# A change to a kernel

A Trainium2 kernel in raw Bass. Each change is traced through the code before it is run; then its result is given, and at the end why.

## The inputs

From the reference program:

~~~python
D_MODEL = 1024
BATCH = 1
SEQ = 512
DEPTH = 2
CHUNK = 64
QBLK = 128
POOL_WIDTH = D_MODEL
POOL_GROUPS = 4
POOL_GROUP = POOL_WIDTH // POOL_GROUPS
POOL_WINDOWS = (2, 4, 8, 16)
DIFF_QK_DIM = 128
DIFF_V_DIM = 2 * DIFF_QK_DIM
DIFF_HEADS = D_MODEL // DIFF_V_DIM
DIFF_QK_WIDTH = DIFF_HEADS * 2 * DIFF_QK_DIM
DIFF_V_WIDTH = DIFF_HEADS * DIFF_V_DIM
ROT_DIM = DIFF_QK_DIM // 4
ROPE_THETA = 500000.0
N_BRANCHES = 2
IN_WIDTH = POOL_WIDTH + 2 * DIFF_QK_WIDTH + DIFF_V_WIDTH + N_BRANCHES * D_MODEL
FFN_HIDDEN = -(-8 * D_MODEL // (3 * 256)) * 256
NORM_EPS = 1e-6
HEAD_DIM = 64
BRANCH_WIDTH = D_MODEL
N_BRANCH = 3
SSM_INNER = BRANCH_WIDTH
SSM_HEAD_DIM = 64
SSM_HEADS = SSM_INNER // SSM_HEAD_DIM
SSM_GROUPS = 4
SSM_HEADS_PER_GROUP = SSM_HEADS // SSM_GROUPS
SSM_STATE = 128
SSM_CONV_DIM = SSM_INNER + 2 * SSM_GROUPS * SSM_STATE
CONV_WIDTH = 4
SSD_CHUNK = 128
SWA_HEADS = BRANCH_WIDTH // HEAD_DIM
SWA_KV_HEADS = 4
SWA_GROUP = SWA_HEADS // SWA_KV_HEADS
def setup_inputs(seed=0):
    out = dict(first_inputs(seed))
    for name, value in second_inputs(seed + 1).items():
        if name != "x":
            out[name + "_2"] = value
    return out
def setup_inputs(seed=0):
    import zlib
    import numpy as np
    out = dict(_drawn_inputs(seed))
    spreads = {}
    factors = {'q_norm_g': 5.807,
     'k_norm_g': 5.933,
     'lam_k2': 4.165,
     'subln_g': 4.354,
     'pool_scale': 4.314,
     'norm2_g': 2.721,
     'conv_b_2': 41.787,
     'sinks_2': 64.0,
     'gate_bias_2': 15.19,
     'norm_w_2': 3.75,
     'd_skip_2': 64.0,
     'ssm_norm_w_2': 5.798,
     'f_bias_2': 64.0}
    for name, (base, spread) in spreads.items():
        noise = np.random.default_rng([zlib.crc32(name.encode()), seed]).standard_normal(out[name].shape)
        drawn = base * np.exp(spread * noise) if base else spread * noise
        out[name] = __import__('jax').numpy.asarray(drawn.astype(out[name].dtype))
    for name, factor in factors.items():
        out[name] = (out[name] * factor).astype(out[name].dtype)
    return out
~~~

## The kernel

This version passes the check below. Parts that the changes do not touch are left out, as marked.

~~~python
import math
from contextlib import ExitStack
import numpy as np
import concourse.bass as bass
from concourse import mybir
F32 = mybir.dt.float32
F32R = mybir.dt.float32r
I32 = mybir.dt.int32
ALU = mybir.AluOpType
ACT = mybir.ActivationFunctionType
AX = mybir.AxisListType
P = 128
D = 1024
S = 512
DEPTH = 2
# ... lines 16 to 28 left out
NWAVES = DEPTH * (N1 + N2)
# ... lines 30 to 32 left out
C_ID, C_ONE, C_LAST, C_ICNT, C_SEL = 0, 128, 256, 384, 448
C_MT, C_WM1, C_WM2 = 464, 592, 1104
# ... lines 35 to 48 left out
SWA_WAVES = (("kv", 0), ("q", 0), ("gate", 0), ("kv", 1), ("q", 1), ("z", 0), ("kv", 2), ("q", 2), ("z", 1), ("gate", 1),
             ("kv", 3), ("q", 3), ("z", 2), ("gate", 2), ("z", 3), ("gate", 3))
SWA_HALVES = [(w, kind, g, h) for w, (kind, g) in enumerate(SWA_WAVES) if w >= 2 for h in range(1 if kind == "kv" else 2)]
SWA_FILL = ((2,), (3, 4), (5,), (6,), (7, 8), (9, 10), (11, 12), (13,), (14, 15), (16, 17), (18, 19), (20,), (21,), (22,), (23,), (24,))
SWA_FIRST = sum(kind != "kv" and h == 0 for _, kind, _, h in SWA_HALVES)
SWA_PAIRS = 4
SWA_STEPS = GROUPS * SWA_PAIRS
def swa_first(i):
    return sum(kind != "kv" and h == 0 for _, kind, _, h in SWA_HALVES[:i + 1])
def swa_drained(i):
    w, kind, _, h = SWA_HALVES[i]
# ... lines 60 to 70 left out
        self.engine, self.sem, self.apart, self.n, self.seen = engine, sem, apart, 0, 0
# ... lines 72 to 84 left out
def program(nc, weights, par1, par2, const, x_in, out, NWAVES=NWAVES):
    ctx = ExitStack()
    with ctx:
# ... lines 88 to 91 left out
        psum = ctx.enter_context(nc.psum_tensor("banks", [P, 8, S], F32))
        def bank(n, m=1):
# ... lines 94 to 102 left out
        cst = sb("cst", [P, C_MT])
# ... lines 104 to 112 left out
        ident = cst[:, C_ID:C_ID + P]
        ones = cst[:, C_ONE:C_ONE + P]
# ... lines 115 to 190 left out
        wave_done = sem("wave_done")
# ... lines 192 to 205 left out
        def _(sp):
            sp.dma_start(x[:, :, :], x_in).then_inc(s_x, 16)
            sp.dma_start(cst[:, :], const[:, 0:C_MT]).then_inc(s_const, 16)
            sp.dma_start(mask_in, const[:, C_MT:C_WM1]).then_inc(s_masks, 16)
# ... lines 210 to 221 left out
        def _(pool):
            PART = WAVE // 4
            def split_wave(p, n):
                pool.wait_ge(raw_full[p], 8 * (n - p) + 16)
                apart(pool)
                def high(c):
                    w = slice(c * PART, (c + 1) * PART)
                    pool.tensor_scalar(whi[p][:, w], raw[p][:, w], 1.0, 1.0, ALU.mult, ALU.mult).then_inc(s("hi_written"), 1)
                def low(c):
                    w = slice(c * PART, (c + 1) * PART)
                    pool.wait_ge(s("hi_written"), 4 * n + c + 1)
                    return pool.tensor_tensor(wlo[p][:, w], raw[p][:, w], whi[p][:, w].bitcast(F32), ALU.subtract)
                high(0)
                for c in range(4):
                    if c < 3:
                        high(c + 1)
                    ins = low(c)
                ins.then_inc(split, 1)
            for p in range(2):
                split_wave(p, p)
            with pool.Fori(1, NWAVES // 2) as j:
                for p in range(2):
                    pool.wait_ge(wave_done, 2 * j + p - 1)
                    split_wave(p, 2 * j + p)
        @block.tensor
        def _(pe):
            def start_wave(n, p, banks=True):
                pe.wait_ge(split, n + 1)
                if banks:
                    pe.wait_ge(drained[p], n - p + 2)
            def tile_product(dst, p, unit, hi, lo, ks, step=1, start=True, stop=True):
                for i, k in enumerate(ks):
                    w = slice((unit + i * step) * P, (unit + i * step + 1) * P)
                    last_k = i == len(ks) - 1
                    pe.matmul(dst, whi[p][:, w], hi[:, k, :], start=start and i == 0, stop=False)
                    pe.matmul(dst, whi[p][:, w], lo[:, k, :], start=False, stop=False)
                    mm = pe.matmul(dst, wlo[p][:, w], hi[:, k, :], start=False, stop=stop and last_k)
                return mm
            def wave_t(n, p, hi, lo, ready=None, first_bank=None, last_first=False):
                start_wave(n, p)
                first_bank = 2 * p if first_bank is None else first_bank
                if ready is None:
                    for f in range(2):
                        mm = tile_product(bank(first_bank + f), p, f * KT, hi, lo, range(KT))
                        if last_first and f == 0:
                            mm.then_inc(s("last_first"), 1)
                else:
                    for k in range(KT):
                        ready(k)
                        for f in range(2):
                            mm = tile_product(bank(first_bank + f), p, f * KT + k, hi, lo, [k],
                                              start=k == 0, stop=k == KT - 1)
                mm.then_inc(wave_done, 1)
            def filler(products):
                steps = [(dst, p, unit, k) for dst, p, unit in products for k in range(KT)]
                def fill(count):
                    for _ in range(count):
                        dst, p, unit, k = steps.pop(0)
                        mm = tile_product(dst, p, unit + k, xhi, xlo, [k], start=k == 0, stop=k == KT - 1)
                    return mm
                return fill
            def wave_s_blocks(p, blocks):
                for b in blocks:
                    dst = psum[:, 2 + b // 2, (b % 2) * 256:(b % 2) * 256 + 256]
                    t = slice(b * P, (b + 1) * P)
                    for k in range(KT):
                        w = slice(k * 256, (k + 1) * 256)
                        pe.matmul(dst, xhi[:, k, t], whi[p][:, w], start=k == 0, stop=False)
                        pe.matmul(dst, xlo[:, k, t], whi[p][:, w], start=False, stop=False)
                        mm = pe.matmul(dst, xhi[:, k, t], wlo[p][:, w], start=False, stop=k == KT - 1)
                return mm
            def column_sums(dst, src, tiles):
                for b in range(QB):
                    for i, t in enumerate(tiles):
                        mm = pe.matmul(dst[:, b:b + 1], src[:, t, b * P:(b + 1) * P], ones[:, 0:1],
                                       start=i == 0, stop=i == len(tiles) - 1)
                return mm
            def norm_sums(it, i, order):
                pe.wait_ge(s("norm_added"), 4 * it + i + 1)
                for b in range(QB):
                    mm = pe.matmul(psum[:, 4, b:b + 1], merged[:, order[i], b * P:(b + 1) * P], ones[:, 0:1],
# ... lines 303 to 311 stand in the diff
                        between(k // 3)
                    if k % 2 == 0:
                        pe.wait_ge(s(name), 4 * L + k // 2 + 1)
                for i in range(4):
# ... lines 316 to 321 stand in the diff
            pe.wait_ge(s_const, 16)
            for i in range(4):
# ... lines 324 to 330 stand in the diff
                start_wave(base + W_POOLW, 0, banks=False)
                for g in range(4):
                    pe.wait_ge(s("pooled"), 4 * L + g + 1)
                    if g >= 2:
                        pe.wait_ge(s("pool_read"), 4 * L + g - 1)
                    for f in range(2):
                        mm = tile_product(bank(4 + 2 * (g % 2) + f), 0, g * 4 + f * 2, yhi, ylo, (2 * g, 2 * g + 1))
                    mm.then_inc(s("pool_done"), 1)
                pe.wait_ge(s("pool_read"), 4 * L + 4)
                mm = pe.matmul(psum[:, 4, 0:2], ones, lamc[:, 0:2], start=True, stop=True)
                mm.then_inc(wave_done, 1)
                pe.wait_ge(s_setup, 2)
                def tail(it, step):
                    if step == 0:
                        pe.wait_ge(s("o_added"), it + 1)
                        column_sums(psum[:, 4, 0:QB], sq4, [0]).then_inc(s("o_sums"), 1)
                    else:
                        pe.wait_ge(s("o_diag"), it + 1)
                        pe.matmul(bank(5), ones, sq4[:, 2, :], start=True, stop=True).then_inc(s("o_spread"), 1)
                def outputs_read(it):
                    pe.wait_ge(s("o_out"), it)
                def head(h, first):
                    it = L * HEADS1 + h
                    n = base + 4 * h + W_HEAD
                    start_wave(n, 1)
                    if not first:
                        outputs_read(it)
                    tile_product(bank(2), 1, 0, xhi, xlo, range(KT))
                    if not first:
                        tail(it - 1, 0)
                    tile_product(bank(3), 1, KT, xhi, xlo, range(KT)).then_inc(wave_done, 1)
                    if not first:
                        tail(it - 1, 1)
                    wave_t(n + 1, 0, xhi, xlo)
                    start_wave(n + 2, 1)
                    wave_s_blocks(1, (0, 1))
                    pe.wait_ge(s("qk_out"), 2 * it + 2)
                    for t in range(4):
                        mm = column_sums(psum[:, 0, 4 * t:4 * t + 4], sq4, [t])
                    mm.then_inc(s("qk_sums"), 1)
                    wave_s_blocks(1, (2,))
                    pe.wait_ge(s("k_diag"), it + 1)
                    for t in range(2):
                        mm = pe.matmul(bank(t), ones, sq4[:, t, :], start=True, stop=True)
                    mm.then_inc(s("k_spread"), 1)
                    wave_s_blocks(1, (3,)).then_inc(wave_done, 1)
                    pe.wait_ge(s("k_ready"), it + 1)
                    def scores(u):
                        i, c = divmod(u, 2)
                        if u >= 3:
                            pe.wait_ge(s("probs1"), 8 * it + u - 2)
                        dst = psum[:, 4 + u % 3, 0:(i + 1) * P]
                        pe.matmul(dst, qk[:, c, i * P:(i + 1) * P], qk[:, 2 + c, 0:(i + 1) * P], start=True, stop=True)\
                          .then_inc(s("scores1"), 1)
                    def turn(i):
                        pe.wait_ge(s("weights1"), 4 * it + i + 1)
                        if i:
                            pe.wait_ge(s("turned_out1"), 4 * it + i)
                        for j in range(i + 1):
                            mm = pe.transpose(psum[:, 7, j * P:(j + 1) * P], pr[:, 0, j * P:(j + 1) * P], ident)
                        mm.then_inc(s("turned1"), 1)
                    fill = filler([(bank(0), 0, 0), (bank(1), 0, KT)])
                    for u in range(3):
                        scores(u)
                    start_wave(n + 3, 0)
                    fill(3)
                    turn(0)
                    scores(3)
                    scores(4)
                    fill(3)
                    turn(1)
                    scores(5)
                    scores(6)
                    fill(3)
                    turn(2)
                    scores(7)
                    fill(5)
                    turn(3)
                    fill(1)
                    pe.wait_ge(s("turned_out1"), 4 * it + 4)
                    for f in range(2):
                        for j in range(QB):
                            mm = pe.matmul(psum[:, 2 + f, j * P:S], vt[:, j, f * P:(f + 1) * P], at[:, j, j * P:S],
                                           start=j == 0, stop=j == QB - 1)
                    mm.then_inc(s("o_done"), 1)
                    fill(1).then_inc(wave_done, 1)
                head(0, True)
                with pe.Fori(1, HEADS1) as h:
# ... lines 419 to 425 stand in the diff
                    wave_t(base + 2 * j + W_FFN, 1, xhi, xlo)
                    wave_t(base + 2 * j + W_FFN + 1, 0, xhi, xlo)
                def down(i, p, k0, start=False, stop=False):
                    start_wave(base + W_DOWN + i, p, banks=False)
                    for f in (4, 5, 0, 1, 2, 3, 6, 7) if stop else (4, 5, 6, 7, 2, 3, 0, 1):
                        if start and f == 2:
                            pe.wait_ge(drained[1], base + W_DOWN + 1)
                        if start and f == 0:
                            pe.wait_ge(drained[0], base + W_DOWN + 3)
                        for k2 in range(2):
                            w = slice((k2 * KT + f) * P, (k2 * KT + f + 1) * P)
                            pe.matmul(bank(f), whi[p][:, w], hhi[:, k0 + k2, :], start=start and k2 == 0, stop=False)
                            pe.matmul(bank(f), whi[p][:, w], hlo[:, k0 + k2, :], start=False, stop=False)
                            mm = pe.matmul(bank(f), wlo[p][:, w], hhi[:, k0 + k2, :], start=False,
                                           stop=stop and k2 == 1)
                        if stop and f in (5, 1, 3):
                            mm.then_inc(s("down_pair"), 1)
                    mm.then_inc(wave_done, 1)
                down(0, 1, 2, start=True)
                pe.wait_ge(s("hidden"), FT * (L + 1))
                apart(pe)
                with pe.Fori(0, 4) as j:
                    down(2 * j + 1, 0, 4 * j + 4)
                    down(2 * j + 2, 1, 4 * j + 6)
# ... lines 450 to 459 stand in the diff
                        if p == 0:
                            normed(L + 2 * DEPTH)(k)
                        mm = tile_product(bank(2 * p), p, k, xhi, xlo, [k], start=k == 0, stop=k == KT - 1)
                    mm.then_inc(wave_done, 1)
                def head_columns():
                    pe.wait_ge(s("head_rows"), L + 1)
                    apart(pe)
                    for a in range(2):
                        for c in range(QB):
                            src = (ya[0:16, 0, :] if a == 0 else cbs[0:16, :])[:, c * P:(c + 1) * P]
                            mm = pe.transpose(psum[:, 4, (a * QB + c) * 16:(a * QB + c + 1) * 16], src, ident[0:16, 0:16])
                    mm.then_inc(s("head_cols"), 1)
                def chunk_sums():
                    pe.wait_ge(s("cols_out"), L + 1)
                    pe.matmul(psum[:, 5, 0:64], cst[:, C_LAST:C_LAST + P], cols[:, 1, :, :].rearrange("p c h -> p (c h)"),
                              start=True, stop=True).then_inc(s("chunk_sums"), 1)
                def ssm_tail(it, step):
                    if step == 0:
                        pe.wait_ge(s("ya_added"), it + 1)
                        column_sums(psum[:, 4, 0:QB], dm, [0]).then_inc(s("ya_sums"), 1)
                    else:
                        pe.wait_ge(s("ya_diag"), it + 1)
                        pe.matmul(bank(5), ones, cbs[:, :], start=True, stop=True).then_inc(s("ya_spread"), 1)
                def ssm(g, first):
                    it = L * GROUPS + g
                    n = base + 4 * g + W_SSM
                    start_wave(n, 0)
                    tile_product(bank(0), 0, 0, xhi, xlo, range(KT))
                    if not first:
                        ssm_tail(it - 1, 0)
                    tile_product(bank(1), 0, KT, xhi, xlo, range(KT)).then_inc(wave_done, 1)
                    if first:
                        head_columns()
                    else:
                        ssm_tail(it - 1, 1)
                    start_wave(n + 1, 1)
                    tile_product(bank(2), 1, 0, xhi, xlo, range(KT))
                    if first:
                        chunk_sums()
                    tile_product(bank(3), 1, KT, xhi, xlo, range(KT)).then_inc(wave_done, 1)
                    pe.wait_ge(s("ssm_ready"), it + 1)
                    start_wave(n + 2, 0)
                    tile_product(bank(0), 0, 0, xhi, xlo, range(KT))
                    fill = filler([(bank(1), 0, KT), (bank(2), 1, 0), (bank(3), 1, KT)])
                    for t in range(3):
                        if t:
                            mm = fill((3, 5)[t - 1])
                        if t == 2:
                            mm.then_inc(wave_done, 1)
                        pe.wait_ge(s("conv"), 4 * it + t + 1)
                        for c in range(QB):
                            mm = pe.transpose(psum[:, 7 - t, c * P:(c + 1) * P], cv[:, t, c * P:(c + 1) * P], ident)
                        mm.then_inc(s("ssm_turned"), 1)
                    pe.wait_ge(s("conv"), 4 * it + 4)
                    for c in range(QB):
                        mm = pe.matmul(psum[:, 4, c * P:(c + 1) * P], cv[:, 2, c * P:(c + 1) * P], cv[:, 3, c * P:(c + 1) * P],
                                       start=True, stop=True)
                    mm.then_inc(s("ssm_turned"), 1)
                    start_wave(n + 3, 1)
                    fill(2)
                    pe.wait_ge(s("ssm_evac"), 2 * it + 2)
                    for t in range(2):
                        mm = pe.matmul(bank(4 + t), selp[:, t * P:(t + 1) * P], cum[:, 0, :], start=True, stop=True)
                    mm.then_inc(s("decay_rows"), 1)
                    pe.wait_ge(s("xdt"), it + 1)
                    for c in range(3):
                        mm = pe.matmul(psum[:, 6 + c // 2, (c % 2) * 256:(c % 2) * 256 + 256], btok[:, c, :], xd2[:, c, :],
                                       start=True, stop=True)
                    mm.then_inc(s("states"), 1)
                    def rows(r):
                        if r == 0:
                            pe.wait_ge(s("decay_out"), it + 1)
                        if r >= 2:
                            pe.wait_ge(s("seg_read"), 4 * it + r - 1)
                        pe.matmul(bank(4 + r % 2), sel[:, r, :], cum[:, 0, :], start=True, stop=False)
                        for c in range(QB):
                            mm = pe.matmul(psum[:, 4 + r % 2, c * P:(c + 1) * P], identr[:, :], seg_mask[:, :],
                                           start=False, stop=c == QB - 1)
                        mm.then_inc(s("seg"), 1)
                    def within(r):
# ... lines 540 to 582 left out
                def swa_turn_v(g):
                    pe.wait_ge(s("swa_kv"), L * GROUPS + g + 1)
                    for b in range(QB):
                        mm = pe.matmul(psum[:, 7, b * 64:(b + 1) * 64], swa_kv[64:128, b, :],
                                       cst[64:128, C_ID + 64:C_ID + 128], start=True, stop=True)
                    mm.then_inc(s("swa_v"), 1)
                def swa_fill(i, first, last):
                    w, kind, _, half = SWA_HALVES[i]
                    n, p, dst = swa + w, w % 2, bank(3 - i % 2)
                    if first == 0:
# ... lines 593 to 596 left out
                        elif i > 1:
                            q, count = swa_drained(i - 2)
                            pe.wait_ge(drained[q], swa + count)
# ... lines 600 to 690 left out
                wave_t(fox + 1, 1, xhi, xlo, first_bank=0)
                start_wave(fox + 2, 0)
                wave_s_blocks(0, range(QB)).then_inc(wave_done, 1)
                def fox_scores(k):
                    g, m = divmod(k, PAIRS)
                    if m == 0:
                        pe.wait_ge(drained[1], fox + 4 * g + 4)
                        pe.wait_ge(drained[0], fox + 4 * g + 4)
                        pe.wait_ge(s("fox_ready"), L * GROUPS + g + 1)
                    if k:
                        pe.wait_ge(s("fox_probs"), 2 * STEPS * L + 2 * k - 1)
                    r, i = fox_unit(2 * k)
                    w = (i + 1) * P
                    q = fox_q[g % 2]
                    for h in range(2):
                        o = 64 * h
                        pe.matmul(psum[:, 4 + (2 * k + h) % 3, 0:w], q[o:o + 64, r // 2, i * P:w],
                                  q[o:o + 64, 2 + r // 2, 0:w], start=True, stop=False)
                    for h in range(2):
                        pe.matmul(psum[:, 4 + (2 * k + h) % 3, 0:w], sel[:, r + h, :], cum[:, 1, 0:w],
                                  start=False, stop=True).then_inc(s("fox_scores"), 1)
                def fox_turn(u):
                    pe.wait_ge(s("fox_weights"), 2 * STEPS * L + u + 1)
                    if u:
                        pe.wait_ge(s("fox_pt"), 2 * STEPS * L + u)
                    for j in range(fox_unit(u)[1] + 1):
                        mm = pe.transpose(psum[:, 7, j * P:(j + 1) * P], pr2[:, u % 2, j * P:(j + 1) * P], ident)
                    mm.then_inc(s("fox_turned"), 1)
                def fox_output(k):
                    g, m = divmod(k, PAIRS)
                    r, i = fox_unit(2 * k)
                    if m == 0:
                        pe.wait_ge(s("fox_read"), L * GROUPS + g + 1)
                        pe.wait_ge(drained[0], fox + 4 * g + 6)
                    pe.wait_ge(s("fox_pt"), 2 * STEPS * L + 2 * k + 2)
                    for j in range(i + 1):
                        for h in range(2):
                            mm = pe.matmul(psum[64 * h:64 * h + 64, r // 2, i * P:(i + 1) * P],
                                           fox_v[g % 2][:, j, (r + h) * 64:(r + h + 1) * 64],
                                           pt2[:, (2 * k + h) % 4, j * P:(j + 1) * P], start=j == 0, stop=j == i)
                    mm.then_inc(s("fox_outputs"), 1)
                def half_wave(w, half, tokens):
                    n, p = fox + 3 + w, (w + 1) % 2
                    def fill(first, last):
                        if first == 0:
                            if half == 0:
                                start_wave(n, p, banks=False)
                            pe.wait_ge(drained[1 - p], n + p + half + 1)
                        for k in range(first, last):
                            if tokens:
                                b = 2 * half + k // 4
                                t, dst = slice(b * P, (b + 1) * P), psum[:, 2 + half, (b % 2) * 256:(b % 2) * 256 + 256]
                                for k2 in (2 * (k % 4), 2 * (k % 4) + 1):
                                    c = slice(k2 * 256, (k2 + 1) * 256)
                                    pe.matmul(dst, xhi[:, k2, t], whi[p][:, c], start=k2 == 0, stop=False)
                                    pe.matmul(dst, xlo[:, k2, t], whi[p][:, c], start=False, stop=False)
                                    mm = pe.matmul(dst, xhi[:, k2, t], wlo[p][:, c], start=False, stop=k2 == KT - 1)
                            else:
                                mm = tile_product(bank(2 + half), p, half * KT + k, xhi, xlo, [k], start=k == 0, stop=k == KT - 1)
                        if last == KT:
                            mm.then_inc(wave_done if half else s("first_half"), 1)
                    return fill
                fox_scores(0)
                for k in range(STEPS):
                    g, m = divmod(k, PAIRS)
                    fill = half_wave(fox_wave(g, m), m % 2, m >= 6 and g < GROUPS - 1)
                    if k == 0:
                        fill(0, 3)
                    if k + 1 < STEPS:
                        fox_scores(k + 1)
                    fill(0 if k else 3, 4)
                    fox_turn(2 * k)
                    fill(4, 6)
                    if k:
                        fox_output(k - 1)
                    fox_turn(2 * k + 1)
                    fill(6, 8)
                fox_output(STEPS - 1)
                for half in range(2):
                    half_wave(4 * GROUPS, half, False)(0, KT)
# ... lines 771 to 777 stand in the diff
            def copy_hi(dst, src, name):
                act.activation(dst, src, ACT.Copy).then_inc(s(name), 1)
            def squares(it, order, output=None):
                for i, t in enumerate(order):
                    if output is not None and i == 3:
                        act.wait_ge(s("x_last"), output + 1)
                        act.activation(merged[:, t, :], x[:, t, :], ACT.Square).then_inc(s("last_squared"), 1)
                        act.wait_ge(s("x_pair"), 4 * it + i - 3)
                        act.activation(merged[:, t + 1, :], x[:, t + 1, :], ACT.Square).then_inc(s("norm_squared"), 1)
                        continue
                    if not isinstance(it, int):
                        act.wait_ge(s("x_pair"), 4 * it + i - 3)
                    act.activation(merged[:, t:t + 2, :], x[:, t:t + 2, :], ACT.Square).then_inc(s("norm_squared"), 1)
            def norm(name, it):
                for t in range(KT):
                    act.wait_ge(s(name + "_scaled"), KT * it + t + 1)
                    copy_hi(xhi[:, t, :], merged[:, t, :], name + "_hi")
            act.wait_ge(s_x, 16)
            squares(0, IN_ORDER)
            with act.Fori(0, DEPTH) as L:
                base = L * N1
                act.wait_ge(s("x_out"), L + 1)
                act.dma_start(par[:, 0:NP1], par1[L]).then_inc(s_par, 16)
                act.wait_ge(s_par, 16 * (L + 1))
                norm("norm", 2 * L)
                for g in range(4):
                    act.wait_ge(wave_done, base + 2 * g + 1)
                    act.wait_ge(s("pool_taken"), 4 * L + g + 1)
                    act.activation(pb[0][:, :, 16:], bank(0, 2), ACT.Copy).then_inc(drained[0], 2)
                    act.wait_ge(wave_done, base + 2 * g + 2)
                    act.activation(sg[:, 2 * g:2 * g + 2, :], bank(2, 2), ACT.Tanh, scale=0.5).then_inc(drained[1], 2)
                    act.wait_ge(s("pool_avg"), 4 * L + g + 1)
                    copy_hi(yhi[:, 2 * g:2 * g + 2, :], ppool[:, :, :], "pool_hi")
                act.wait_ge(wave_done, base + W_HEAD)
                act.activation(lamc[:, 2:4], psum[:, 4, 0:2], ACT.Exp).then_inc(s("lam_exp"), 1)
                act.wait_ge(s("phase1"), L + 1)
                apart(act)
                with act.Fori(0, HEADS1) as h:
                    it = L * HEADS1 + h
                    n = base + 4 * h + W_HEAD
                    for c, (b0, gain) in enumerate(((2, P_QG), (0, P_KG))):
                        act.wait_ge(wave_done, n + c + 1)
                        own.begin()
                        own(act.activation(sq4[:, 2 * c:2 * c + 2, :], bank(b0, 2), ACT.Square))
                        own(act.activation(qk[:, 2 * c:2 * c + 2, :], bank(b0, 2), ACT.Copy, scale=par[:, gain:gain + 1]))
                        for to, source in ((0, 32), (32, 0)):
                            own(act.activation(at[to:to + 32, 2 * c:2 * c + 2, :], psum[source:source + 32, b0:b0 + 2, :],
                                               ACT.Copy, scale=par[source:source + 32, gain:gain + 1]))
                        own.done()
                        act.nop().then_inc(s("qk_out"), 1)
                        act.nop().then_inc(drained[1 - c], 2)
                    act.wait_ge(wave_done, n + 3)
                    act.activation(vt[:, :, :], bank(2, 2).rearrange("p a (b n) -> p (a b) n", b=2), ACT.Copy).then_inc(drained[1], 2)
                    def expo(u):
                        i, c = divmod(u, 2)
                        act.wait_ge(s("max1"), 8 * it + u + 1)
                        if c == 0 and i:
                            act.wait_ge(s("turned1"), 4 * it + i)
                        act.activation(pr[:, c, 0:(i + 1) * P], psum[:, 4 + u % 3, 0:(i + 1) * P], ACT.Exp,
                                       bias=nm[:, u:u + 1], scale=-1.0,
                                       accum_out=rs[:, u:u + 1]).then_inc(s("probs1"), 1)
                    def turned_out(i):
                        act.wait_ge(s("turned1"), 4 * it + i + 1)
                        act.activation(at[:, 0:i + 1, i * P:(i + 1) * P],
                                       psum[:, 7, 0:(i + 1) * P].rearrange("p (j n) -> p j n", n=P),
                                       ACT.Copy).then_inc(s("turned_out1"), 1)
                    for i in range(QB):
                        expo(2 * i)
                        expo(2 * i + 1)
                        turned_out(i)
                    act.wait_ge(s("o_done"), it + 1)
                    act.activation(at[:, 0:2, :], bank(2, 2), ACT.Copy).then_inc(s("o_out"), 1)
                    act.wait_ge(s("o_out"), it + 1)
                    act.activation(sq4[:, 0:2, :], at[:, 0:2, :], ACT.Square).then_inc(s("o_squared"), 1)
                    act.wait_ge(wave_done, n + 4)
                    act.activation(qk[:, 0:2, :], bank(0, 2), ACT.Tanh, scale=0.5).then_inc(s("gate1"), 1)
                    act.wait_ge(s("head_done"), it + 1)
                    apart(act)
                    copy_hi(yhi[:, bass.ds(2 * h, 2), :], merged[:, bass.ds(2 * h, 2), :], "merged_hi")
                squares(2 * L + 1, IN_ORDER, L)
# ... lines 858 to 867 left out
            act.wait_ge(s("x_out"), DEPTH + 1)
# ... lines 869 to 871 left out
            with act.Fori(0, DEPTH) as L:
                base = L * N2 + DEPTH * N1
                act.wait_ge(s("x_out2"), L + 1)
                act.dma_start(par[:, 0:NP2], par2[L]).then_inc(s_par, 16)
                act.wait_ge(s_par, 16 * (L + DEPTH + 1))
                norm("norm", L + 2 * DEPTH)
# ... lines 878 to 1087 left out
                squares(L + 2 * DEPTH + 1, IN_ORDER, L + DEPTH)
        @block.vector
        def _(dve):
            own = Steps(dve, dve_own, apart)
            def rsqrt(sums, n, scale):
# ... lines 1093 to 1097 left out
                for _ in range(3):
# ... lines 1099 to 1147 left out
            with dve.Fori(0, DEPTH) as L:
# ... lines 1149 to 1159 left out
                for g in range(4):
# ... lines 1161 to 1169 left out
                    own(dve.tensor_tensor(pfix[:, :, :], src[:, :, 16:32],
                                          cst[:, None, C_ICNT + 16 * g:C_ICNT + 16 * g + 16].to_broadcast([P, 2, 16]),
# ... lines 1172 to 1278 left out
                            dve.tensor_tensor(x[:, t + 1, :], x[:, t + 1, :], bank(2 * p + 1), ALU.add).then_inc(s("x_pair"), 1)
# ... lines 1280 to 1307 left out
                    dve.tensor_tensor(x[:, t:t + 2, :], x[:, t:t + 2, :], bank(t, 2), ALU.add).then_inc(s("x_pair"), 1)
# ... lines 1309 to 1314 left out
            with dve.Fori(0, DEPTH) as L:
                base = L * N2 + DEPTH * N1
                dve.wait_ge(s_par, 16 * (L + DEPTH + 1))
                norm("norm", L + 2 * DEPTH, R_N)
# ... lines 1319 to 1361 left out
                def pick(g):
                    picked = cst[:, bass.ds(4 * g + C_SEL, 4), None]
# ... lines 1364 to 1538 left out
                def swa_gated(g):
                    yg = fox_y[g % 2]
                    p, count = swa_drained(SWA_HALVES.index((SWA_WAVES.index(("z", g)), "z", g, 1)))
                    dve.wait_ge(s("swa_outputs"), SWA_STEPS * L + SWA_PAIRS * (g + 1))
                    dve.wait_ge(drained[p], swa + count)
# ... lines 1544 to 1651 left out
                residual(base + W_OUT2, 0, L + 2 * DEPTH + 1, L + DEPTH)
                dve.nop().then_inc(s("x_out2"), 1)
            norm("norm", 3 * DEPTH, R_FN)
# ... lines 1655 to 1712 left out
def params1(d):
    tables = []
    for i in range(DEPTH):
# ... lines 1716 to 1722 left out
def params2(d):
# ... lines 1724 to 1728 left out
    for i in range(DEPTH):
# ... lines 1730 to 1742 left out
def consts():
# ... lines 1744 to 1752 left out
    c[:, C_MT:C_MT + P] = np.where(col >= row, 0, NEG)
# ... lines 1754 to 1770 left out
def kernel(**inputs):
# ... lines 1772 to 1774 left out
    waves = [w for i in range(DEPTH) for w in pack1(i, d)] + [w for i in range(DEPTH) for w in pack2(i, d)]
# ... lines 1776 to 1788 left out
~~~

## The check

Each version is built for the chip and then run in the instruction-level simulator with its race detector on. The run must end, and the outputs must be finite and agree with the reference within bounds. A version can fail by a data race, a semaphore race, a deadlock, NaN or inf, wrong values, a read of memory that it has not written, or a refusal by the build. The simulator fills memory that was never written with NaN and refuses most reads of bytes that still belong to an earlier tile.

## Change 1, to the kernel above

~~~diff
--- before.py
+++ after.py
@@ -303,9 +303,15 @@
                                    start=i == 0 and b == 0, stop=i == 3, skip_group_check=True)
                 if i == 3:
                     mm.then_inc(s("norm_sums"), 1)
-            def norm_spread(it):
+            def keep_busy(count):
+                for _ in range(count):
+                    pe.matmul(psum[:, 6, 0:C_MT], ones, cst[:, :], start=True, stop=True)
+            def norm_spread(it, busy):
+                keep_busy(busy)
                 pe.wait_ge(s("norm_diag"), it + 1)
                 pe.matmul(bank(5), ones, sg[:, 0, :], start=True, stop=True).then_inc(s("norm_spread"), 1)
+                if busy:
+                    keep_busy(2)
             def output_waves(first, q, name, L, it, between=None, operand=(yhi, ylo)):
                 def ready(k):
                     if between is not None and k in (1, 4):
@@ -316,6 +322,7 @@
                     wave_t(first + i, (q + i) % 2, *operand, ready if i == 0 else None, last_first=i == 3)
                     if i:
                         norm_sums(it, i - 1, IN_ORDER)
+                keep_busy(1)
                 norm_sums(it, 3, IN_ORDER)
             def normed(it):
                 return lambda k: pe.wait_ge(s("norm_split"), KT * it + k + 1)
@@ -324,7 +331,7 @@
                 norm_sums(0, i, IN_ORDER)
             with pe.Fori(0, DEPTH) as L:
                 base = L * N1
-                norm_spread(2 * L)
+                norm_spread(2 * L, 4)
                 for g in range(4):
                     wave_t(base + 2 * g, 0, xhi, xlo, normed(2 * L) if g == 0 else None)
                     wave_t(base + 2 * g + 1, 1, xhi, xlo)
@@ -419,7 +426,7 @@
                     head(h, False)
                 outputs_read((L + 1) * HEADS1)
                 output_waves(base + W_OUT1, 1, "merged1", L, 2 * L + 1, lambda step: tail((L + 1) * HEADS1 - 1, step))
-                norm_spread(2 * L + 1)
+                norm_spread(2 * L + 1, 7)
                 wave_t(base + W_FFN, 1, xhi, xlo, normed(2 * L + 1))
                 wave_t(base + W_FFN + 1, 0, xhi, xlo)
                 with pe.Fori(1, FT // 2) as j:
@@ -450,10 +457,12 @@
                 down(9, 0, 20)
                 down(10, 1, 0, stop=True)
                 for i in range(4):
+                    if i == 3:
+                        keep_busy(2)
                     norm_sums(2 * L + 2, i, DOWN_ORDER)
             with pe.Fori(0, DEPTH) as L:
                 base = L * N2 + DEPTH * N1
-                norm_spread(L + 2 * DEPTH)
+                norm_spread(L + 2 * DEPTH, 4)
                 for p in range(2):
                     start_wave(base + p, p)
                     for k in range(KT):
@@ -771,7 +780,7 @@
                 pe.wait_ge(s("fox_read"), (L + 1) * GROUPS + 1)
                 projection(base + W_PC, 2)
                 output_waves(base + W_OUT2, 0, "merged2", L, L + 2 * DEPTH + 1, operand=(xhi, xlo))
-            norm_spread(3 * DEPTH)
+            norm_spread(3 * DEPTH, 0)
         @block.scalar
         def _(act):
             own = Steps(act, act_own, apart)
~~~

### Trace

1. The diff, hunk by hunk.
 - Hunk 1 adds `keep_busy(count)`, matmuls of `ones` by `cst[:, :]` into `psum[:, 6, 0:C_MT]`. `norm_spread` gains `busy`, with filler before its wait and two more matmuls after its spread.
 - Hunk 2 puts `keep_busy(1)` before the last `norm_sums` of `output_waves`.
 - Hunk 3 passes 4 at the top of the first layer loop.
 - Hunk 4 passes 7 before the FFN.
 - Hunk 5 puts `keep_busy(2)` before the fourth `norm_sums` after `down(10, ...)` and passes 4 in the second layer loop.
 - Hunk 6 passes 0 at the end.
 No semaphore, wait or allocation changes.

2. Operand legality. `C_MT` is 464 and `cst` is `[P, C_MT]`, so the moving operand is 128 by 464 and the output is 464 fp32 columns, 1856 bytes. The Trainium skill's PSUM page limits a matmul output to one 2 KiB bank, and this fits bank 6. `ones` is `cst[:, 128:256]`, a 128 by 128 stationary operand of the same tensor, and `column_sums` already uses it in a matmul. `start=True, stop=True` makes each filler a closed group. This closes.

3. Is `cst` written before the first filler? `sp.dma_start(cst[:, :], const[:, 0:C_MT]).then_inc(s_const, 16)` fills all 464 columns. PE runs `pe.wait_ge(s_const, 16)` before the first `norm_sums` loop, which precedes `norm_spread(2 * L, 4)`. The full count of 16 means that the data has landed. The large negative mask begins at column 464 of `const` and is not included, and nothing reads the filler result. NaN and unwritten reads close here.

4. Does the filler damage an open group? `norm_sums` accumulates in bank 4 with `start` only at i=0, b=0, and `keep_busy` falls between i=2 and i=3. By the PSUM page, a `first_mm` clears bits only in the bank that it writes, so bank 6 does not touch bank 4. `norm_spread` writes bank 5. In `output_waves` the waves use `2 * p`, so banks 0 to 3. The sums survive.

5. First layer loop, top. At L=0 no earlier phase used bank 6, so four fillers, the wait, the spread and two fillers are free. At L=1 the preceding `norm_sums(2, 3, DOWN_ORDER)` waited for `norm_added >= 12`, all four pairs, so bank 6's residual read precedes. Later, pooling with g=1 writes banks 6 and 7 through `bank(4 + 2 * (g % 2) + f)`. That is PE after PE, and matmuls complete in program order. It starts with `start=True`, so old filler values are overwritten.

6. `output_waves` in the first phase. Bank 6 was last used for `scores(5)`, at 4 + 5 % 3 = 6, and for `scores(2)` before that. Can ACT or DVE still be reading it? `expo(5)` waits for `max1`. `turn(2)` waits for `weights1 >= 8*it + ...` in its own count, 4*it+3. The final `o_done` follows `turned_out1 >= 4*it+4`, which ACT increments after all eight `expo` calls. `outputs_read((L + 1) * HEADS1)` then waits for `o_out` of the last head. The tails in `between` use banks 4 and 5. The single filler therefore follows every read of bank 6.

7. `norm_spread(2L+1, 7)`: FFN waves use banks 0 to 3, and no engine reads bank 6 until `down`. `down(0, 1, 2, start=True)` visits f=4,5,6,7,2,3,0,1, and bank 6's first matmul has `start=True`. Filler contents cannot join the sum.

8. The hard place is `keep_busy(2)` at i == 3 after `down(10, 1, 0, stop=True)`. Its f order is 4,5,0,1,2,3,6,7, so bank 6 holds the last pair's result. DVE consumes it by `dve.tensor_tensor(x[:, t:t + 2, :], x[:, t:t + 2, :], bank(t, 2), ALU.add)` with `x_pair`. Before the filler, PE has waited only for `norm_added >= 4*it + 3`. Can the fourth residual add still be reading bank 6? The printed pool, PE and ACT code (ACT partly left out) shows no increment of `norm_added`; the adds appear to be DVE's.

9. The third `norm_added` needs the third pair's squares, and ACT makes those after `x_pair` 3. If DVE issues the fourth residual add while ACT squares pair three, the third norm addition follows it on DVE. The skill's PSUM page calls the VectorE queue strict FIFO, so the read of banks 6 and 7 would be ahead of the signalled instruction. With the other interleaving (third addition before the fourth residual), the filler would overwrite unread data. The deciding lines around 1280 to 1314 are left out, so no failure follows from a printed line. Placing the filler exactly at i == 3, not earlier, fits the lagged order, though that proves nothing.

10. Second layer loop. At L=0 its `norm_spread` follows the last `norm_sums` of step 8, so bank 6 is drained. The SSM transposes that follow write `psum[:, 7 - t, ...]`, bank 6 at t=1, again PE after PE. Before `output_waves` in this loop, `fox_scores` used banks 4 to 6. `fox_output(STEPS - 1)` waits for `fox_pt` through the last unit, which depends on the weights and so on the probabilities read from those banks. `projection(base + W_PC, 2)` is printed only as a call; its definition is left out. At L=1 `norm_spread` follows `output_waves`, with bank 6 still idle.

11. Deadlock: the fillers carry no wait and no increment, so every count keeps its value. They only delay PE. `norm_spread(3 * DEPTH, 0)` skips both blocks, so the end of the program is unchanged.

12. Weighing. Operands, initial contents, groups and counts close. The riskiest access is the filler at i == 3 on bank 6 against the last residual read. The FIFO order on DVE, if the fourth residual add precedes the third norm addition, closes it, with hidden lines leaving a remainder. A failure there would be a race on bank 6. The forecast is a pass with moderate confidence.

Verdict before the run: it passes the check (chance of passing: 69 in 100).

### Result

The version failed with a data race.

~~~text
PsumBankConflict: PSUM bank conflict (core 0): PE WRITE(banks) and the earlier DVE READ(banks) both use PSUM bank 6, partitions 0-31, and nothing orders them: the earlier instruction is DVE instruction #462 and engine PE is only synchronized with DVE instructions through #461.
Prior Instruction I-9938 : DVE TensorTensor wait:S[wave_done]>=R[DVE_tmp_9935] out=[dt.float32@x_set+3072:[[4096, 128], [1, 1024]]] in=[dt.float32@x_set+3072:[[4096, 128], [1, 1024]], dt.float32@banks_set+3072:[[4096, 128], [1, 1024]]] op=AluOpType.add  update:S[x_pair]++1
Current Instruction I-2313 :  PE Matmult out=[dt.float32@banks_set+3072:[[4096, 128], [1, 464]]] in=[dt.float32@cst_set:[[464, 128], [1, 464]], dt.float32@cst_set+128:[[464, 128], [1, 128]]] start_tensor_calc=True stop_tensor_calc=True tile_size=(128, 128) tile_position=(0, 0) 
~~~

## Trying a fix

Steps 8 and 9's open interleaving occurred: DVE #462 adds `bank(t, 2)` at t=6 (offset 3072), while PE, ordered through #461, writes bank 6 in `keep_busy(2)` at `i == 3`. That filler needs a bank already read: bank 5, from the first pair.

~~~diff
--- before.py
+++ after.py
@@ -304,7 +304,7 @@
                 if i == 3:
                     mm.then_inc(s("norm_sums"), 1)
-            def keep_busy(count):
+            def keep_busy(count, b=6):
                 for _ in range(count):
-                    pe.matmul(psum[:, 6, 0:C_MT], ones, cst[:, :], start=True, stop=True)
+                    pe.matmul(psum[:, b, 0:C_MT], ones, cst[:, :], start=True, stop=True)
             def norm_spread(it, busy):
                 keep_busy(busy)
@@ -459,5 +459,5 @@
                 for i in range(4):
                     if i == 3:
-                        keep_busy(2)
+                        keep_busy(2, 5)
                     norm_sums(2 * L + 2, i, DOWN_ORDER)
             with pe.Fori(0, DEPTH) as L:
~~~

The add that reads banks 4 and 5 is already ordered before `norm_sums` at i=0 writes bank 4, so bank 5 is free at i=3. The open sums in bank 4 stay intact, and `norm_spread` later restarts bank 5 on PE. Later bank 6 fillers follow the fourth `norm_added` wait. Counts stay the same. The remaining risk is a hidden reader of bank 5, or of bank 6 near `output_waves`. Chance of passing: 88 in 100.

The patched version passed the check.

The run confirms that the two fillers at `i == 3` no longer conflict; the patched version was not run on a chip. The patch cures the fault without new waits and keeps every filler. That bank 5 holds the first pair added rests on left-out lines (`DOWN_ORDER`, DVE's loop); the printed order of `f` and the pass fit it. No other printed filler needs mending.

## Why change 1 failed

Before PE writes a bank, a wait must cover the other engine's last access to it, here DVE's read in the fourth residual add; the message and the PSUM page, by bank × quadrant, agree. Before the change `norm_sums` wrote bank 4 alone, and PE's later writes to bank 6 came after the fourth `norm_added` wait. The run could go wrong on a chip too: overlapping accesses raise `PSUM_COLLISION` and read wrong data, and the filler could overwrite unread sums.

The trace in hindsight. Step 8 had named the right access, and step 9 set out both orders of the fourth residual add and the third norm addition. Step 9 then let the filler's placement lean towards the safe order, while granting that it proves nothing. Strict FIFO issue helps only if the signalled instruction stands behind the read, which no printed line showed. The printed `down` order already gave bank 6 to the last pair, and the printed `norm_sums` placed its fourth wait after the filler, so no printed wait ordered that read before the write; the order of adds on DVE was needed to make that certain.

Step 4 tested only damage to PE's own groups, which was sound. Step 6 misquoted a wait: `turn(2)` waits for `weights1` to reach `4 * it + 3`, and no `8 * it` enters that count; its conclusion about bank 6 does not depend on this. Step 12 named the riskiest access correctly, then weighed it towards a pass on a condition that had not been established.

To carry over. When filler matmuls are put between waits, find which banks' accesses by other engines the waits completed so far cover; a bank holding the last-consumed pair is not free until a completed wait covers the read of that pair.
